# A change to a kernel

A Trainium2 kernel in raw Bass. Each change is traced through the code before it is run; then its result is given, and at the end why.

## The inputs

From the reference program:

~~~python
D_MODEL = 1024
BATCH = 1
SEQ = 1024
DEPTH = 2
DEC_BATCH = 8
DEC_SEQ = 8
PAST_LEN = 8192
PAGE_SIZE = 128
GLA_HEADS = 4
GLA_DK = 32
GLA_DV = 64
GLA_WIDTH = GLA_HEADS * GLA_DV
GLA_LOWRANK = 16
GLA_GATE_TAU = 16.0
GLA_CHUNK = 32
LRU_WIDTH = 256
LRU_BLOCKS = 4
LRU_BLOCK_W = LRU_WIDTH // LRU_BLOCKS
CONV_WIDTH = 4
LRU_C = 8.0
MLA_HEADS = 8
MLA_NOPE = 64
MLA_ROPE = 32
MLA_V = 64
MLA_WIDTH = MLA_HEADS * MLA_V
MLA_Q_LORA = 256
MLA_KV_LORA = 128
ROPE_THETA = 10000.0
ATTN_Q_BLOCK = 128
MIX_WIDTH = GLA_WIDTH + LRU_WIDTH + MLA_WIDTH
D_FF = -(-8 * D_MODEL // (3 * 256)) * 256
DEEPNORM_ALPHA = (2.0 * DEPTH) ** 0.25
DEEPNORM_BETA = (8.0 * DEPTH) ** -0.25
IN_SIZES = (GLA_HEADS * GLA_DK, GLA_HEADS * GLA_DK, GLA_WIDTH, GLA_WIDTH, GLA_LOWRANK,
            LRU_WIDTH, LRU_WIDTH, MLA_Q_LORA, MLA_KV_LORA, MLA_ROPE)
IN_COLS = sum(IN_SIZES)
kernel_name = 'hybrid_gla_rglru_mla_deepnorm_adaln_step'
~~~

The reference program's inputs, by name, type and shape:

~~~text
x_prompt: float32 [1, 1024, 1024]
x_sample: float32 [8, 8, 1024]
c_prompt: float32 [1, 1024]
c_sample: float32 [8, 1024]
state_gla: float32 [2, 8, 4, 32, 64]
state_lru: float32 [2, 8, 256]
state_conv: float32 [2, 8, 3, 256]
cache_ckv: float32 [2, 640, 128, 128]
cache_krope: float32 [2, 640, 128, 32]
page_table: int32 [8, 64]
ln_in_g: float32 [1024]
ln_in_b: float32 [1024]
w_ada: float32 [2, 1024, 6144]
b_ada: float32 [2, 6144]
w_in: float32 [2, 1024, 1712]
gla_w_gate: float32 [2, 16, 128]
gla_b_gate: float32 [2, 128]
gla_norm_g: float32 [2, 64]
lru_conv_w: float32 [2, 4, 256]
lru_conv_b: float32 [2, 256]
lru_w_a: float32 [2, 4, 64, 64]
lru_b_a: float32 [2, 256]
lru_w_x: float32 [2, 4, 64, 64]
lru_b_x: float32 [2, 256]
lru_lambda: float32 [2, 256]
mla_q_norm_g: float32 [2, 256]
mla_w_uq: float32 [2, 256, 8, 96]
mla_kv_norm_g: float32 [2, 128]
mla_w_uk: float32 [2, 128, 8, 64]
mla_w_uv: float32 [2, 128, 8, 64]
w_out: float32 [2, 1024, 1024]
ln1_g: float32 [2, 1024]
ln1_b: float32 [2, 1024]
ffn_w_gu: float32 [2, 1024, 5632]
ffn_w_down: float32 [2, 2816, 1024]
ln2_g: float32 [2, 1024]
ln2_b: float32 [2, 1024]
~~~

## The kernel

This version passes the check below. Parts that the changes do not touch are left out, as marked.

~~~python
from contextlib import ExitStack
import numpy as np
import concourse.bass as bass
from concourse import mybir
F32 = mybir.dt.float32
BF16 = mybir.dt.bfloat16
F32R = mybir.dt.float32r
I32 = mybir.dt.int32
ALU = mybir.AluOpType
ACT = mybir.ActivationFunctionType
AX = mybir.AxisListType
P = 128
D = 1024
KD = D // P
DEPTH = 2
assert DEPTH == 2
TP = 1024
SB, ST = 8, 8
TS = SB * ST
T = TP + TS
# ... lines 21 to 26 stand in the diff
TAU = 16.0
GC = 32
LRU_C = 8.0
H, NOPE, ROPE, VD = 8, 64, 32, 64
HALF = ROPE // 2
QL, L = 256, 128
ROPE_THETA = 10000.0
DFF = 2816
NF = DFF // P
ALPHA = (2.0 * DEPTH) ** 0.25
SCALE = (NOPE + ROPE) ** -0.5
NEG = -1e30
NPG = PAST // PAGE
KT_N = PAST // P
NCH = 4
CT = 768
CA = 512
CB = LOWRANK + QL + L + ROPE
B_DQ, B_KV, B_KR = LOWRANK, LOWRANK + QL, LOWRANK + QL + L
Q_ADA, Q_LN1G, Q_LN1B, Q_LN2G, Q_LN2B = 0, 48, 56, 64, 72
Q_CW, Q_CB, Q_BA, Q_BX, Q_LAM, Q_N = 80, 88, 90, 92, 94, 96
M_SH1, M_SC1, M_G1, M_SH2, M_SC2, M_G2 = 0, 8, 16, 24, 32, 40
C_ID, C_GP, C_LP, C_MP, C_GS, C_LS, C_MS, C_BD = 0, 128, 388, 516, 644, 780, 844, 908
C_CM, C_ONE, C_SM, C_RT, C_RC, C_CS, C_RM, C_SEL, C_II, C_N = 1164, 1292, 1420, 1932, 2220, 3308, 3820, 3828, 3837, 3901
def up(n):
    return -(-n // 32) * 32
def rows(blk):
    return P if blk < SMP else TS
def constants(n_phys):
    c = np.zeros((P, C_N), np.float32)
    c[:, C_ID:C_ID + P] = np.eye(P)
    i = np.arange(P)
    for n, ch, g, l, m in ((P, GC, C_GP, C_LP, C_MP), (TS, ST, C_GS, C_LS, C_MS)):
        t = i[:n]
        same = t[:, None] // ch == t[None, :] // ch
        tri = same & (t[:, None] <= t[None, :])
        ref = same & (t[:, None] % ch <= ch // 2 - 1)
        c[:n, g:g + n] = (tri * 1.0 - ref * 1.0) / TAU
        c[:n, g + n:g + 2 * n] = tri / TAU
        c[:n, g + 2 * n:g + 2 * n + n // ch] = (t[:, None] // ch == np.arange(n // ch)[None, :]) / TAU
        c[:n, l:l + n] = (same & (t[:, None] > t[None, :])) / TAU
        c[:n, m:m + n] = tri
    for h in range(H_GLA):
        c[DK * h:DK * h + DK, C_BD + DV * h:C_BD + DV * h + DV] = 1.0
    c[:, C_CM:C_CM + P] = np.where(i[:, None] < i[None, :], NEG, 0.0)
    c[:, C_ONE:C_ONE + P] = 1.0
    ks = np.arange(TS)
# ... lines 74 to 92 left out
def build(nc, a, out, n_phys):
    ctx = ExitStack()
    with ctx:
        base0 = -(-nc.sbuf_base // 64) * 64
        def at(name, off, shape, dt=F32):
            return nc.alloc_sbuf_tensor_at(name, shape, dt, offset=base0 + off)[:]
# ... lines 99 to 117 left out
        TMPF = at("ffn_sample_tmp", o, [P, 2, TS]); o += up(2 * TS * 4)
        KRT = at("kr_sampleT", o, [ROPE, TS]); o += up(TS * 4)
        o_small = o
# ... lines 121 to 129 left out
        TOKA = at("gv_gg", o, [P, NBLK, CA]); o += up(NBLK * CA * 4)
# ... lines 131 to 143 left out
        def sem(name):
            s = held[-1].enter_context(nc.semaphore(name))
            taken.append(s.num)
# ... lines 147 to 157 left out
        def run(stage, *args):
            with ExitStack() as own:
                held.append(own)
# ... lines 161 to 175 left out
        def group_norm(name, zr, g_col, b_col, sh, sc, added, beside=False, md=None):
# ... lines 177 to 197 left out
            def back(pe, g, c):
                t0, w = GROUPS[g]
# ... lines 200 to 237 left out
            def keep(eng, par, g, c):
                t0, w = GROUPS[g]
# ... lines 240 to 256 left out
                        back(pe, g, c)
            def on_act(act, g, step):
                if g == 0 and step == 4:
                    act.wait_ge(xd, 1)
                if step < 3:
                    root(act, 3 * g + step)
                if 1 <= step <= 3:
                    norm(act, 3 * g + step - 1)
                if step >= 4:
                    keep(act, 0, g, 2 * (step - 4))
            def on_dve(dve, lk, g, step):
                if step < 3:
                    stats(dve, lk, 3 * g + step)
                if 1 <= step <= 3:
                    scale(dve, lk, 3 * g + step - 1)
                if step >= 4:
                    keep(dve, 1, g, 2 * (step - 4) + 1)
            def params(dve):
                dve.tensor_scalar(PRM[:, g_col:g_col + 16], PRM[:, g_col:g_col + 16], ALPHA, None, ALU.mult).then_inc(xd, 1)
                dve.wait_ge(xd, 1)
            def samples(dve):
                hs = HT[:, :, TP:T].rearrange("p c (b t) -> p c b t", b=SB)
                xs = XT[:, :, TP:T].rearrange("p c (b t) -> p c b t", b=SB)
                dve.wait_ge(ea, 12)
                dve.wait_ge(ed, 12)
                dve.tensor_tensor(hs, xs, bc(ADA[:, sc:sc + KD, 1:9], ST), ALU.mult).then_inc(pm, 1)
                dve.wait_ge(pm, 1)
                ins = dve.tensor_tensor(hs, hs, bc(ADA[:, sh:sh + KD, 1:9], ST), ALU.add)
                if md is not None:
                    ins.then_inc(md[1], 1)
            def last_kept(eng):
                eng.wait_ge(ea, 12)
                eng.wait_ge(ed, 12)
            return on_pe, on_act, on_dve, params, samples, last_kept
        def modulate_prompt(eng, c, sh, sc):
            i, o = XT[:, c, 0:TP], HT[:, c, 0:TP]
            s, b = ADA[:, sc + c, 0:1], ADA[:, sh + c, 0:1]
            if eng is nc.scalar or c % 2 == 0:
                eng.activation(o, i, ACT.Identity, bias=b, scale=s)
            else:
                eng.tensor_scalar(o, i, s, b, ALU.mult, ALU.add)
        def modulate_samples(eng, done, sh, sc):
            for c in range(KD):
                hs = HT[:, c, TP:T].rearrange("p (b t) -> p b t", b=SB)
                xs = XT[:, c, TP:T].rearrange("p (b t) -> p b t", b=SB)
                eng.tensor_tensor(hs, xs, bc(ADA[:, sc + c, 1:9], ST), ALU.mult).then_inc(done, 1)
            eng.wait_ge(done, KD)
# ... lines 304 to 311 stand in the diff
            if wp < w:
                tmp = tmp[:, c % 2, :]
                lk(eng.tensor_tensor(tmp.rearrange("p (b t) -> p b t", b=SB),
                                     ps[:, wp:w].rearrange("p (b t) -> p b t", b=SB),
                                     bc(ADA[:, gate + c, 1:9], ST), ALU.mult))
                ins = eng.tensor_tensor(XT[:, c, TP:T], XT[:, c, TP:T], tmp, ALU.add)
            ins.then_inc(done, 1)
        def three_passes(pe, o, wh, wl, xh, xl, first, last):
            wh, wl, xh, xl = (v.bitcast(F32R) for v in (wh, wl, xh, xl))
            pe.matmul(o, wh, xh, start=first, stop=False)
            pe.matmul(o, wh, xl, start=False, stop=False)
            return pe.matmul(o, wl, xh, start=False, stop=last)
        def ada_vectors(eng, done, ps, n_m):
            eng.tensor_tensor(ADA[:, 0:n_m], ps[:, 0:n_m * 9].rearrange("p (m n) -> p m n", n=9),
                              bc(PRM[:, Q_ADA:Q_ADA + n_m], 9), ALU.add).then_inc(done, 1)
            eng.wait_ge(done, 1)
            for m in (M_SC1, M_SC2)[0:1 if n_m <= M_SC2 else 2]:
                eng.tensor_scalar(ADA[:, m:m + 8, :], ADA[:, m:m + 8, :], 1.0, 1.0 / ALPHA, ALU.add,
                                  ALU.mult).then_inc(done, 1)
        def of(name, at=None):
            v = a[name] if name in a else out[name]
            names = "abcdefg"[:len(v.shape) - 1]
            return v[bass.ds(layer[0] if at is None else at, 1)].rearrange(f"o {' '.join(names)} -> (o {names[0]}) {' '.join(names[1:])}")
        layer = [None]
        NA1 = 4
        o = r1 + up(NBLK * D * 4)
        WADA = at("w_ada_first", o, [P, NA1, 4, KD, P]); o += NA1 * 4 * KD * P * 4
        AV1 = at("ada_rows_first", o, [P, NA1, 512]); o += NA1 * 512 * 4
        assert o <= end
        def ada_quarter(pe, acc, src, k):
            j = k % 4
            return pe.matmul(acc[32 * j:32 * j + 9], CTT[:, k, :], src, start=(k < 4), stop=(k >= 4))
        WAN = at("w_ada_pair", o_ht + 4 * T * 4, [P, 2, 2, KD, P])
        AEV = at("ada_rows", (end - 1024) // 32 * 32, [P, 256])
        ADA_PAIRS, ADA_BLK = 24, 3
        def ada_row(m):
            return None if m < M_G1 else DEPTH - 1 - layer[0]
        def ada_load(eng, pairs, s_aw, s_aa):
            for q, p in enumerate(pairs):
                if q >= 2:
                    eng.wait_ge(s_aa, q - 1)
                eng.dma_start(WAN[:, q % 2], of("w_ada", ada_row(2 * p))[2 * p:2 * p + 2].rearrange(
                    "m p k n -> p m k n")).then_inc(s_aw[q % 2], 16)
        def ada_turn(pe, p):
            for m in (2 * p, 2 * p + 1):
                ins = pe.matmul(bank(7)[:, m * 9:m * 9 + 9], AEV[:, (m % 2) * P:(m % 2) * P + P],
                                CST[:, C_SEL:C_SEL + 9], start=True, stop=True)
# ... lines 359 to 384 left out
        o_thi = (o_small, o_in + 2 * KD * P * 4, o_in + 3 * KD * P * 4)
# ... lines 386 to 388 left out
        KRN = at("kr_turned", o_small + KD * P * 4, [P, NBLK, ROPE])
        assert o_small + KD * P * 4 + NBLK * ROPE * 4 <= r1
# ... lines 391 to 398 left out
        def stage_in():
# ... lines 400 to 402 left out
            s_ev = (sem("in_read_act"), sem("in_read_dve"))
            items = [("B", b, 0) for b in range(NBLK)] + [("A", b, 0) for b in range(NBLK)]
            GT0, NT = len(items), 6
            items += [("T", m, n) for m in range(NT) for n in range(3)]
# ... lines 407 to 412 left out
            with nc.Block() as block:
                @block.sync
                def _(sp):
# ... lines 416 to 418 left out
                    sp.dma_start(PRM[:, 0:Q_ADA + M_G1], of("params")[:, 0:Q_ADA + M_G1]).then_inc(s_p, 16)
                    sp.dma_start(PRM[:, Q_ADA + M_G1:Q_ADA + 48],
                                 of("params", ada_row(M_G1))[:, Q_ADA + M_G1:Q_ADA + 48]).then_inc(s_p, 16)
# ... lines 422 to 435 left out
                def _(pe):
                    def part(g, k):
                        kind, i, n = items[g]
                        first, last = k == 0, k == KD - 1
                        if kind == "T":
                            t0, w = GROUPS[n]
# ... lines 442 to 454 left out
                    for g in range(8, len(items)):
                        kind, i, n = items[g]
                        pe.wait_ge(s_ev[g % 2], (g - 8) // 2 + 1)
# ... lines 458 to 464 left out
                def read(eng, par, g):
# ... lines 466 to 471 left out
                    kind, i, n = items[g]
                    eng.wait_ge(s_mm, g + 1)
                    ps = bank(g % 8)
                    if kind == "A":
                        ins = put(TOKA[0:rows(i), i, :], ps[0:rows(i), 0:CA])
                    elif kind == "B":
                        ins = put(TOKB[0:rows(i), i, :], ps[0:rows(i), 0:CB])
                    else:
                        t0, w = GROUPS[n]
                        wp = min(t0 + w, TP) - t0
                        if i == 0:
                            ins = put(GQT[:, t0:t0 + w], ps[:, 0:w], DK ** -0.5)
                        elif i == 1:
                            ins = put(GKT[:, t0:t0 + w], ps[:, 0:w])
                        elif i >= 4:
                            eng.wait_ge(s_mn, 1)
                            ins = put(LG[:, i - 4, t0:t0 + w], ps[:, 0:w])
                        else:
                            ins = put(LXP[:, i - 2, 3 + t0:3 + t0 + wp], ps[:, 0:wp])
                            if wp < w:
                                ins = put(LXS[:, i - 2, :, 3:3 + ST],
                                          ps[:, wp:w].rearrange("p (b t) -> p b t", b=SB))
                    ins.then_inc(s_ev[par], 1)
                @block.scalar
                def _(act):
# ... lines 497 to 499 left out
                    def latent_squares(step):
                        if step == 0:
                            act.wait_ge(s_mz, 1)
                            act.wait_ge(s_ev[0], NBLK - NBLK // 2)
                            act.wait_ge(s_ev[1], NBLK // 2)
# ... lines 505 to 522 left out
                    for g in range(len(items)):
# ... lines 524 to 531 left out
                def _(dve):
# ... lines 533 to 536 left out
                    def kr_rope():
# ... lines 538 to 542 left out
                        dve.wait_ge(s_ev[0], NBLK - NBLK // 2)
                        dve.wait_ge(s_ev[1], NBLK // 2)
# ... lines 545 to 550 left out
                    def latent_norm(g):
# ... lines 552 to 563 left out
                        for blk in {27: range(0, 5), 29: range(5, NBLK)}.get(g, ()):
# ... lines 565 to 577 left out
                    for g in range(len(items)):
# ... lines 579 to 593 left out
        o = o_small
# ... lines 595 to 620 left out
        GN = at("gla_norm_g", o_small + 2880, [P, DV])
        assert o_small + 2880 + 256 <= r1
# ... lines 623 to 628 left out
        def stage_gla():
# ... lines 630 to 656 left out
            with nc.Block() as block:
# ... lines 658 to 677 left out
                def _(pool):
# ... lines 679 to 701 left out
                    gate = TOKA[:, :, 256:512].rearrange("p b (h v) -> p b h v", h=H_GLA)
                    for h in range(H_GLA):
                        ins = pool.tensor_tensor(gate[:, :, h, :], gate[:, :, h, :],
# ... lines 705 to 712 left out
                def _(pe):
# ... lines 714 to 792 left out
                    def lru_gates(c, w):
                        pe.wait_ge(s_xc, c + 1)
                        for i, (t0, n) in enumerate(GROUPS):
# ... lines 796 to 832 left out
                def turned(eng, copy, par, done):
                    for g in range(par, len(turns), 2):
# ... lines 835 to 837 left out
                        copy(HT[:, c, b0 * P:b0 * P + w], bank(g % 3)[:, 0:w]).then_inc(done, 1)
                @block.scalar
                def _(act):
# ... lines 841 to 852 left out
                    for g in range(len(GCHUNKS)):
                        v, ps = gate_tmp(g)
                        act.wait_ge(s_gp, g + 1)
                        ins = act.activation(v, ps, ACT.Abs)
# ... lines 857 to 899 left out
                    def sigmoids(c, w):
                        dst, b = ((LR[:, c], Q_BA), (LI[c], Q_BX))[w]
                        for i, (t0, n) in enumerate(GROUPS):
# ... lines 903 to 1119 left out
        HP = H // 2
# ... lines 1121 to 1137 left out
        RTMP = at("rope_tmp", o_small, [P, 384])
        NM = at("mla_neg_max", o_small + 1536, [P, 2])
        SUMS = at("mla_sums", o_small + 1568, [P, 4])
        def stage_mla_prompt():
# ... lines 1142 to 1157 left out
            QORD = (7, 0, 6, 1, 5, 2, 4, 3)
            def probs(i):
                return (PRS if i // 2 % 2 else PRL)[:, i % 2]
            items = [(hp, qb, f) for hp in range(HP) for qb in QORD for f in range(2)]
            NI, PER = len(items), 2 * SMP
# ... lines 1163 to 1167 left out
            for hp in range(1, HP):
                for j in range(NPJ):
                    pj_at.setdefault((hp - 1) * PER + 5 + j, []).append((hp, j))
# ... lines 1171 to 1175 left out
            def before(i):
                return max([x for x in range(i) if pbank(x) == pbank(i)], default=None)
            tb = []
            t_of = {}
            for i, (hp, qb, f) in enumerate(items):
                for j0 in range(0, qb + 1, 4):
                    t_of.setdefault(i, []).append(len(tb))
                    tb.append((i, j0, min(4, qb + 1 - j0)))
            def blocks(g):
                return range(4 * g, min(4 * g + 4, NBLK))
            with nc.Block() as block:
# ... lines 1187 to 1199 left out
                def _(pool):
# ... lines 1201 to 1207 left out
                    for n, i in enumerate(on_pool):
                        hp, j = order[i]
                        _, g, f = proj[j]
                        t0, w = GROUPS[g]
# ... lines 1212 to 1224 left out
                def _(pe):
# ... lines 1226 to 1246 left out
                    def project(i):
# ... lines 1248 to 1254 left out
                        ps = bank(pbank(i))
                        if kind == "q":
                            t0, w = GROUPS[n]
                            for k in range(2):
                                ins = pe.matmul(ps[:, 0:w], WUQ[:, k, 2 * hp + f, :], QNT[:, k, t0:t0 + w],
                                                start=(k == 0), stop=(k == 1))
                        elif kind == "k":
                            ins = pe.matmul(ps, (WUK0, WUK1)[hp // 2][:, (hp % 2) * P:(hp % 2) * P + P],
                                            CKT[:, n * 512:n * 512 + 512], start=True, stop=True)
                        else:
                            pe.wait_ge(s_pa, hp * NPJ + proj.index(("q", 2, f)) + 1)
                            ins = pe.matmul(ps[:, 0:TS], WUKT[:, 2 * hp + f, :], QT[0:NOPE, 2 * (hp % 2) + f, TP:T],
                                            start=True, stop=True)
                        ins.then_inc(s_pj, 1)
                    def scores(i):
                        hp, qb, f = items[i]
# ... lines 1271 to 1299 left out
                    def values(m):
                        hp, qb, _ = items[2 * m]
# ... lines 1302 to 1323 left out
                    for i in range(NI + 6):
                        if i < NI:
                            scores(i)
                        for blk in v_at.get(i, ()):
# ... lines 1328 to 1333 left out
                        for hp, j in pj_at.get(i, []):
# ... lines 1335 to 1344 left out
                def turned(eng, copy, g):
                    kind, i, c = turns[g]
                    eng.wait_ge(s_t, g + 1)
                    ps = bank(g % 8)
                    t0 = 4 * i * P
                    w = min(512, T - t0)
                    if kind == "w":
                        ins = copy(WUKT[:, 4 * i:4 * i + 4, :].rearrange("p h k -> p (h k)"), ps[0:NOPE, :])
                    elif kind == "k" and i == 2:
                        ins = copy(KRT, ps[0:ROPE, 0:w])
                    elif kind == "k":
                        ins = copy(KT[64:96, 0, t0:t0 + w], ps[0:ROPE, 0:w])
                    elif kind == "c":
                        ins = copy(CKT[:, t0:t0 + w], ps[:, 0:w])
                    else:
                        ins = copy(QNT[:, c, t0:t0 + w], ps[:, 0:w])
                    return ins
                def scores_item(i):
                    return (items[i][1] + 1) * P
                @block.scalar
                def _(act):
                    for g in t_act:
                        turned(act, act.copy, g).then_inc(s_ta, 1)
                    def read(i):
# ... lines 1369 to 1371 left out
                        ps = bank(pbank(i))
                        if hp >= 2 and j == 0:
                            act.wait_ge(s_sc, (hp - 1) * PER)
                        if kind == "q":
                            t0, w = GROUPS[n]
                            ins = act.copy(QT[0:NOPE, 2 * (hp % 2) + f, t0:t0 + w], ps[0:NOPE, 0:w])
                        elif kind == "k":
                            ins = act.copy(KT[0:NOPE, 2 * (hp % 2), n * 512:n * 512 + 512], ps[0:NOPE, :])
                        else:
                            ins = act.copy(QLAT[:, :, 2 * hp + f, :], ps[:, 0:TS].rearrange("p (b t) -> p b t", b=SB))
                        ins.then_inc(s_pa, 1)
                    def keep(m):
                        hp, qb, _ = items[2 * m]
# ... lines 1385 to 1397 left out
                    for i in range(NI):
# ... lines 1399 to 1408 left out
                        for blk in v_at.get(i, ()):
                            if blk % 2 == 0:
                                v_kept(blk)
                        for hp, j in pj_at.get(i, []):
# ... lines 1413 to 1417 left out
                def _(dve):
# ... lines 1419 to 1422 left out
                    def read(i):
# ... lines 1424 to 1428 left out
                        ps = bank(pbank(i))
                        if hp >= 2 and j == 0:
                            dve.wait_ge(s_sc, (hp - 1) * PER)
                        if kind == "k":
                            dve.tensor_copy(KT[0:NOPE, 2 * (hp % 2) + 1, n * 512:n * 512 + 512],
                                            ps[NOPE:P, :]).then_inc(s_pd, 1)
                            return
                        t0, w = GROUPS[n]
# ... lines 1437 to 1441 left out
                        dve.tensor_tensor(QT[64:96, s, t0:t0 + w], ps[64:96, 0:w],
                                          CST[64:96, C_RC + t0:C_RC + t0 + w], ALU.mult)
                        dve.tensor_tensor(RTMP[64:96, 0:w], ps[96:128, 0:w],
# ... lines 1445 to 1467 left out
                    for i in range(NI + 3):
# ... lines 1469 to 1474 left out
                        for blk in v_at.get(i, ()):
                            if blk % 2:
                                v_kept(blk)
                        for hp, j in pj_at.get(i, []):
# ... lines 1479 to 1495 left out
        o = o_small
# ... lines 1497 to 1508 left out
        def stage_mla_sample():
# ... lines 1510 to 1527 left out
            with nc.Block() as block:
# ... lines 1529 to 1642 left out
                def key_group(eng, copy, s, i, done):
# ... lines 1644 to 1649 left out
                    copy(dst, src).then_inc(done, 1)
                def probs_turned(eng, copy, s, y, done):
# ... lines 1652 to 1654 left out
                    copy(PDT[:, s % 2, y].rearrange("p i k -> p (i k)"), bank(5 + y)).then_inc(done, 1)
# ... lines 1656 to 1710 left out
                    for i in D_GROUPS:
                        key_group(dve, dve.tensor_copy, 0, i, s_kd)
                    for s in range(NS):
                        maximum(s)
                        if s + 1 < NS:
                            for i in D_GROUPS:
                                key_group(dve, dve.tensor_copy, s + 1, i, s_kd)
                        if s:
                            accumulate(s - 1)
                        probs_turned(dve, dve.tensor_copy, s, 0, s_pd)
                    accumulate(NS - 1)
                    dve.wait_ge(s_fp, 1)
                    lk(dve.tensor_copy(HMX[:, 0, :], bank(0)[0:SB, 0:P]))
                    lk(dve.tensor_tensor(HMX[:, 1, 0:64], HMX[:, 0, 0:64], HMX[:, 0, 64:P], ALU.min))
                    dve.tensor_tensor(HMX[:, 2].rearrange("p (f q) -> p f q", f=2),
                                      HMX[:, 1, 0:64].unsqueeze(1).to_broadcast([SB, 2, 64]),
                                      HMX[:, 0].rearrange("p (f q) -> p f q", f=2), ALU.subtract).then_inc(s_f, 1)
                    dve.wait_ge(s_fw, 1)
                    dve.tensor_tensor(FND[:, 1, :], LTD, FND[:, 0, :], ALU.mult).then_inc(s_f, 1)
                    dve.wait_ge(s_fp, 3)
                    lk(dve.reciprocal(FND[:, 1, :], bank(2)[:, 0:SB]))
                    lk(dve.tensor_tensor(FND[:, 0, :], FND[:, 0, :], FND[:, 1, :], ALU.mult))
                    dve.tensor_tensor(ACC, ACC, bc(FND[:, 0, :], L), ALU.mult).then_inc(s_f, 1)
                    dve.wait_ge(s_fo, 1)
                    dve.tensor_copy(OLT.rearrange("p b h t -> p (b h t)"), bank(5)).then_inc(s_fk, 1)
                    for h in range(H):
                        dve.wait_ge(s_w, h + 1)
                        r = 64 * (h % 2)
                        dve.tensor_copy(HT[r:r + 64, 4 + h // 2, TP:T], bank(h % 4)[r:r + 64, 0:TS]).then_inc(s_wc, 1)
        PARTS = [(0, 6), (6, 12), (12, 17), (17, NF)]
        NKU = 6
        NSW = 3
        o = r1
        MXH, MXL = at("mix_hi", o, [P, KD, T]), at("mix_lo", o_ht, [P, KD, T])
        HH, HL = at("h_hi", o, [P, KD, T]), at("h_lo", o_ht, [P, KD, T]); o += up(KD * T * 4)
        WOR, WOL = at("w_out", o, [P, KD, KD, P]), at("w_out_lo", o, [P, KD, KD, P])
        WRAW, WLO = at("w_ffn", o, [P, NSW, KD, P]), at("w_ffn_lo", o, [P, NSW, KD, P])
        o_woh = (end - KD * D * 4) // 64 * 64
        WOH = at("w_out_hi", o_woh, [P, KD, KD, P])
        o_whi = o_woh + (KD - NSW) * D * 4
        WHI = at("w_ffn_hi", o_whi, [P, NSW, KD, P])
        o_u = o + NSW * D * 4
        UT, UL = at("ffn_act", o_u, [P, NKU, T]), at("ffn_act_lo", o_u, [P, NKU, T]); o_u += NKU * T * 4
        UHR = at("ffn_act_hi", o_u, [P, NKU, T]); o_u += NKU * T * 4
        assert o_u <= o_whi
        o += KD * D * 4
        TMPR = at("sample_tmp", o, [P, 2, TS]); o += 2 * TS * 4
# ... lines 1758 to 1764 stand in the diff
        WDH = at("w_down_hi", r1 + 3 * D * 4 + 4 * NKL * P * 4, [P, 4, NKL, P])
        assert 3 * D * 4 + 8 * NKL * P * 4 <= KD * T * 4
        LAST_ORDER = (0, 5, 6, 1, 2, 7, 4, 3)
        LN1_LAST = {0: (0, 1), 1: (2,), 2: (3,), 3: (4, 5), 4: (6, 7)}
        def uh(k):
            return UHR[:, NKU - 1 - k]
        def stage_out_ffn():
            s_ow = [sem(f"w_out_{k}_in") for k in range(KD)]
            s_om, s_ev = sem("out_group_done"), sem("out_added")
            s_xh, s_xl, s_oh, s_ol = (sem(x) for x in ("mix_rounded", "mix_rest", "w_out_rounded", "w_out_rest"))
            s_md = (sem("h_modulated_act"), sem("h_modulated_dve"))
            s_w = [sem(f"w_ffn_{i}_in") for i in range(NSW)]
            s_w0, s_wt = sem("w_tail_0_in"), [sem(f"w_tail_{c}_in") for c in range(4, KD)]
            s_wh, s_wl, s_hh, s_hl = (sem(x) for x in ("w_ffn_rounded", "w_ffn_split", "h_rounded", "h_split"))
            s_mm, s_sl, s_um, s_uh, s_ul, s_dv = (sem(x) for x in (
                "ffn_group_in_psum", "silu_done", "u_product", "u_rounded", "u_split", "down_added"))
            og = [(c, n) for n in range(2) for c in range(KD)] + [(c, 2) for c in LAST_ORDER]
            pieces = []
            for f0, f1 in PARTS:
                for f in range(f0, f1):
                    pieces += [("g", f, f0, KD, (0, 1, 2)), ("u", f, f0, KD, (0, 1, 2))]
                if f1 < NF:
                    pieces += [("d", c, f0, f1 - f0, (0, 1, 2)) for c in range(KD)]
            IL = len(pieces)
            f0 = PARTS[-1][0]
            pieces += [("d", c, f0, NKL, (n,)) for n in range(3) for c in range(KD)]
            NPC, NLD = len(pieces), IL + KD
# ... lines 1792 to 1797 stand in the diff
                return bank(g % 8 if g < KD else g % 4)
            def out_added(eng, n):
                eng.wait_ge(s_ev, KD * (n + 1))
            def weights(i):
                if i < IL or IL < i < IL + 4:
                    slot, nk = (i if i < IL else i - 1) % NSW, pieces[i][3]
                    return WRAW[:, slot, 0:nk], WLO[:, slot, 0:nk], WHI[:, slot, 0:nk]
                if i == IL:
                    return [v[:, 0:NKL * P].rearrange("p (k n) -> p k n", n=P)
                            for v in (UT[:, NKU - 1], UL[:, NKU - 1], uh(NKU - 1))]
                return [v[:, i - IL - 4] for v in (WDR, WDL, WDH)]
            def arrival(i):
                if i < IL or IL < i < IL + 4:
                    r_ = i if i < IL else i - 1
                    return s_w[r_ % NSW], 16 * (r_ // NSW + 1)
                return (s_w0, 16) if i == IL else (s_wt[i - IL - 4], 16)
            def added(eng, n):
                eng.wait_ge(s_dv, (len(PARTS) - 1) * 3 * KD + (n + 1) * KD)
            ln1_pe, ln1_act, ln1_dve, ln1_params, ln1_samples, ln1_kept = group_norm(
                "ln1", ZG, Q_LN1G, Q_LN1B, M_SH2, M_SC2, out_added, beside=True, md=s_md)
            ln_pe, ln_act, ln_dve, ln_params, ln_samples, _ = group_norm(
                "ln2", ZF, Q_LN2G, Q_LN2B, M_SH1, M_SC1, added)
            home_of = [g % 4 if g < NE or g >= GL + KD else (g - NE + 4) % 8 for g in range(len(gg))]
            home = [bank(b) for b in home_of]
            reader = {"g": s_sl, "u": s_um, "d": s_dv}
            seen, number = {"g": 0, "u": 0, "d": 0}, []
            silu_of = {}
            updated, due = {}, []
            for i, n in gg:
                kind, c = pieces[i][0:2]
                seen[kind] += 1
# ... lines 1829 to 1835 stand in the diff
            for g in range(len(gg)):
                free.append(number[held_by[home_of[g]]] if home_of[g] in held_by else None)
                held_by[home_of[g]] = g
            with nc.Block() as block:
                @block.sync
                def _(sp):
                    for k in range(KD):
                        sp.dma_start(WOR[:, :, k, :], of("w_out")[:, k].rearrange("p (c n) -> p c n", n=P)
                                     ).then_inc(s_ow[k], 16)
                    for i, (kind, c, f0, nk, _) in enumerate(pieces[:NLD]):
                        if i < NSW:
                            sp.wait_ge(s_om, 2 * KD + 2 * i + 2)
                        elif i >= IL + 4:
                            sp.wait_ge(s_mm, ends[IL - 1])
                        elif i > IL:
                            sp.wait_ge(s_mm, ends[min(i - 1 - NSW, IL - 1)])
                        else:
                            sp.wait_ge(s_mm, ends[min(i, IL - 1) - NSW])
                        if kind == "d":
                            src = a["w_down"][bass.ds(layer[0], 1), c, :, f0:f0 + nk]
                        else:
                            src = a["w_gu"][bass.ds(layer[0], 1), 2 * c + (kind == "u")]
                        sp.dma_start(weights(i)[0], src.rearrange("o p k n -> (o p) k n")).then_inc(arrival(i)[0], 16)
                @block.tensor
                def _(pe):
                    def part(g, k):
                        c, n = og[g]
                        t0, w = GROUPS[n]
                        return three_passes(pe, out_home(g)[:, 0:w], WOH[:, c, k, :], WOL[:, c, k, :],
                                            MXH[:, k, t0:t0 + w], MXL[:, k, t0:t0 + w], k == 0, k == KD - 1)
                    for k in range(KD):
                        pe.wait_ge(s_xl, k + 1)
                        pe.wait_ge(s_ol, k + 1)
                        for g in range(8):
                            ins = part(g, k)
                            if k == KD - 1:
                                ins.then_inc(s_om, 1)
                    for g in range(KD, len(og)):
                        n, at_ = divmod(g, KD)
                        pe.wait_ge(s_ev, g - KD + 1 if g < KD + 4 else g - 3)
                        for k in range(KD):
                            ins = part(g, k)
                        ins.then_inc(s_om, 1)
                        for step in LN_BESIDE[n][at_]:
# ... lines 1880 to 1886 stand in the diff
                            pe.wait_ge(*free[g])
                        elif g < 4:
                            pe.wait_ge(s_ev, 2 * KD + 4 + g + 1)
                        else:
                            ln1_kept(pe)
                        if n == 0:
                            pe.wait_ge(s_wl, i + 1)
                        for k in range(nk):
                            if i == 0:
                                pe.wait_ge(s_hl, KD * n + k + 1)
                            if kind == "d" and c == 0:
                                pe.wait_ge(s_ul, 3 * (f0 + k) + n + 1)
                            xh, xl = (uh(k), UL[:, k]) if kind == "d" else (HH[:, k], HL[:, k])
                            ins = three_passes(pe, home[g][:, 0:w], wh[:, k], wl[:, k],
                                               xh[:, t0:t0 + w], xl[:, t0:t0 + w], k == 0, k == nk - 1)
                        ins.then_inc(s_mm, 1)
                        for step in LN1_LAST.get(g, ()):
                            ln1_pe(pe, 2, step)
                        for step in LN_BESIDE[n][c] if i >= NLD else ():
                            ln_pe(pe, n - 1, step)
                    for step in range(8):
                        ln_pe(pe, 2, step)
                def order(split, group, ln1, h_parts, ln):
                    for g, (i, n) in enumerate(gg):
                        group(g, i, n)
                        for step in LN1_LAST.get(g, ()):
                            ln1(2, step)
                        if g == max(LN1_LAST):
                            h_parts(2)
                        if NE < g < NE + NSW:
                            split(g - NE + 2)
                        if n == 0 and i >= NSW and i + 2 < NLD:
                            split(i + 2)
                        for step in LN_BESIDE[n][pieces[i][1]] if i >= NLD else ():
                            ln(n - 1, step)
                    for step in range(8):
                        ln(2, step)
                @block.scalar
                def _(act):
                    def split(i):
                        raw, _, wh = weights(i)
                        act.wait_ge(*arrival(i))
                        act.copy(wh.bitcast(F32R), raw).then_inc(s_wh, 1)
                    def h_rounded(n):
                        t0, w = GROUPS[n]
                        act.wait_ge(s_md[0], 4 * (n + 1))
                        act.wait_ge(s_md[1], 4 * (n + 1) + (n == 2))
                        for k in range(KD):
# ... lines 1935 to 1941 stand in the diff
                                act.wait_ge(s_um, 3 * (f - 1) + n + 1)
                            act.activation(SGT[:, n, 0:w], home[g][:, 0:w], ACT.Silu).then_inc(s_sl, 1)
                        elif kind == "u":
                            act.wait_ge(s_um, 3 * f + n + 1)
                            act.copy(uh(f - f0)[:, t0:t0 + w].bitcast(F32R),
                                     UT[:, f - f0, t0:t0 + w]).then_inc(s_uh, 1)
                    for k in range(KD):
                        act.copy(MXH[:, k].bitcast(F32R), HT[:, k]).then_inc(s_xh, 1)
                        act.wait_ge(s_ow[k], 16)
                        act.copy(WOH[:, :, k, :].bitcast(F32R), WOR[:, :, k, :]).then_inc(s_oh, 1)
                    for g in range(KD, len(og)):
                        n, at_ = divmod(g, KD)
                        if g == 2 * KD:
                            h_rounded(0)
                        for step in LN_BESIDE[n][at_]:
                            ln1_act(act, n - 1, step)
                        if n == 2 and at_ in (3, 5, 7):
                            split((at_ - 3) // 2)
                    h_rounded(1)
                    order(split, group, lambda n, step: ln1_act(act, n, step), h_rounded,
                          lambda n, step: ln_act(act, n, step))
                @block.vector
                def _(dve):
                    lk, lk2 = chain(dve, "out_dve"), chain(dve, "ffn_dve")
                    ln1_params(dve)
                    ln_params(dve)
                    def split(i):
                        raw, wl, wh = weights(i)
                        dve.wait_ge(s_wh, i + 1)
                        dve.tensor_tensor(wl.bitcast(F32R), raw, wh, ALU.subtract).then_inc(s_wl, 1)
                    def h_rest(n):
                        t0, w = GROUPS[n]
                        if n == 2:
                            ln1_samples(dve)
                        for k in range(KD):
# ... lines 1977 to 2005 stand in the diff
                        dve.wait_ge(s_oh, k + 1)
                        dve.tensor_tensor(WOL[:, :, k, :].bitcast(F32R), WOR[:, :, k, :], WOH[:, :, k, :],
                                          ALU.subtract).then_inc(s_ol, 1)
# ... lines 2009 to 2015 stand in the diff
                            ln1_dve(dve, lk, n - 1, step)
                        if n == 2 and at_ in (3, 5, 7):
                            split((at_ - 3) // 2)
                    h_rest(1)
                    order(split, group, lambda n, step: ln1_dve(dve, lk, n, step), h_rest,
                          lambda n, step: ln_dve(dve, lk2, n, step))
                    ln_samples(dve)
        CROW = at("c_rows", o_ht, [9, D])
        SROW = at("silu_rows", o_ht + D * 4, [9, D])
        def stage_start():
            s_cr, s_id, s_ln, s_sel, s_pt, s_ap, s_rest = (sem(x) for x in (
                "c_rows_in", "identity_in", "ln_in_params_in", "selectors_in", "page_rows_in", "ada_params_in", "consts_in"))
            s_x = [sem(f"x_{blk}_in") for blk in range(NBLK)]
            s_w = [sem(f"w_ada_{j}_in") for j in range(NA1)]
            s_eps, s_cv, s_cp, s_ct, s_z = (sem(x) for x in (
                "eps_ready", "c_silu", "c_in_psum", "c_turned", "ada_banks_zero"))
            s_acc, s_row, s_done, s_add = (sem(x) for x in (
                "ada_rows_in_psum", "ada_rows_kept", "ada_turned", "ada_ready"))
            st, sq, rs, nm = (sem("ln_in" + x) for x in ("_mean_var", "_std", "_rstd", "_row_done"))
            tb, ea, ed, xd, pm = (sem("ln_in" + x) for x in (
                "_back_in_psum", "_back_act", "_back_dve", "_params", "_modulated"))
            gg = [(c, n) for c in range(KD) for n in range(3)]
            STAGES = [(0, 8), (8, 16), (16, 24)]
            def back_bank(g):
                return bank(5 + g % 3)
            def keep(eng, g, f):
                c, n = gg[g]
                t0, w = GROUPS[n]
                eng.wait_ge(tb, g + 1)
                f(XT[:, c, t0:t0 + w], back_bank(g)[:, 0:w], PRM[:, Q_LN1G + c:Q_LN1G + c + 1],
                  PRM[:, Q_LN1B + c:Q_LN1B + c + 1]).then_inc((ea, ed)[g % 2], 1)
            with nc.Block() as block:
                @block.sync
                def _(sp):
                    sp.dma_start(CROW, a["c_rows"]).then_inc(s_cr, 16)
                    sp.dma_start(CST[:, 0:P], a["consts"][:, 0:P]).then_inc(s_id, 16)
                    sp.dma_start(PRM[:, Q_LN1G:Q_LN1G + 16], a["ln_in"]).then_inc(s_ln, 16)
                    for blk in range(NBLK):
                        src = a["x_prompt"][blk * P:blk * P + P, :] if blk < SMP else a["x_sample"]
                        sp.dma_start(Z[0:rows(blk), blk, :], src).then_inc(s_x[blk], 16)
                    sp.dma_start(CST[:, C_SEL:C_N], a["consts"][:, C_SEL:C_N]).then_inc(s_sel, 16)
                    for j in range(NA1):
                        sp.dma_start(WADA[:, j], a["w_ada"][DEPTH - 1, 4 * j:4 * j + 4].rearrange(
                            "m p k n -> p m k n")).then_inc(s_w[j], 16)
                    sp.dma_start(PRM[:, Q_ADA:Q_ADA + 48], a["params"][DEPTH - 1, :, Q_ADA:Q_ADA + 48]).then_inc(s_ap, 16)
                    sp.dma_start(IBASE, a["idx_base"]).then_inc(s_pt, 16)
# ... lines 2062 to 2097 left out
                def _(pe):
# ... lines 2099 to 2110 left out
                    def back(g):
                        c, n = gg[g]
                        t0, w = GROUPS[n]
# ... lines 2114 to 2221 left out
def kernel(**inputs):
    import concourse.bacc as bacc
    from concourse.bass_utils import run_bass_kernel_spmd
    x = {k: np.asarray(v) for k, v in inputs.items()}
# ... lines 2226 to 2286 left out
    for k, v in arrays.items():
# ... lines 2288 to 2290 left out
    for k, shape in outs.items():
# ... lines 2292 to 2306 left out
~~~

## The check

Each version is built for the chip and then run in the instruction-level simulator with its race detector on. The run must end, and the outputs must be finite and agree with the reference within bounds. A version can fail by a data race, a semaphore race, a deadlock, NaN or inf, wrong values, a read of memory that it has not written, or a refusal by the build. The simulator fills memory that was never written with NaN and refuses most reads of bytes that still belong to an earlier tile.

## Change 1, to the kernel above

~~~diff
--- before.py
+++ after.py
@@ -21,6 +21,7 @@
 NBLK = 9
 SMP = NBLK - 1
 GROUPS = [(0, 384), (384, 384), (768, 320)]
+WIDE = [(0, 256), (256, 416), (672, 416)]
 PAST, PAGE = 8192, 128
 H_GLA, DK, DV = 4, 32, 64
 LOWRANK = 16
@@ -304,8 +305,8 @@
             for c in range(KD):
                 hs = HT[:, c, TP:T].rearrange("p (b t) -> p b t", b=SB)
                 eng.tensor_tensor(hs, hs, bc(ADA[:, sh + c, 1:9], ST), ALU.add).then_inc(done, 1)
-        def residual(eng, lk, done, tmp, ps, c, n, gate):
-            t0, w = GROUPS[n]
+        def residual(eng, lk, done, tmp, ps, c, span, gate):
+            t0, w = span
             wp = min(t0 + w, TP) - t0
             ins = eng.scalar_tensor_tensor(XT[:, c, t0:t0 + wp], ps[:, 0:wp], ADA[:, gate + c, 0:1],
                                            XT[:, c, t0:t0 + wp], ALU.mult, ALU.add)
@@ -1758,7 +1759,7 @@
         o_zg = o_woh - 3 * D * 4
         ZG = at("ln1_rows", o_zg, [P, 3, D])
         assert o <= o_zg and o_u - 3 * T * 4 >= o_woh and o_u - 2 * NKU * T * 4 + 5 * T * 4 <= o_zg
-        SGT = at("silu_tmp", o_small, [P, 3, 384])
+        SGT = at("silu_tmp", o_small, [P, 3, 416])
         ZF = at("ln2_rows", r1, [P, 3, D])
         NKL = NF - PARTS[-1][0]
         WDR, WDL = (at("w_down" + x, r1 + 3 * D * 4, [P, 4, NKL, P]) for x in ("", "_lo"))
@@ -1792,6 +1793,9 @@
             gg = [(i, n) for i in range(NSW) for n in range(2)] + [(i, 2) for i in range(NSW)]
             NE = 2 * NSW
             gg += [(i, n) for i in range(NSW, NPC) for n in pieces[i][4]]
+            OLD = 4
+            def span(i, n):
+                return WIDE[n] if OLD <= i < IL else GROUPS[n]
             ends = [max(g for g, u in enumerate(gg) if u[0] == i) + 1 for i in range(NPC)]
             GL = ends[IL - 1]
             def out_home(g):
@@ -1829,7 +1833,7 @@
                 number.append((reader[kind], seen[kind]))
                 if kind == "g":
                     silu_of[c, n] = seen[kind]
-                due.append(updated.get((c, n), 0) if kind == "d" else 0)
+                due.append(max((v for (x, _), v in updated.items() if x == c), default=0) if kind == "d" else 0)
                 if kind == "d":
                     updated[c, n] = seen[kind]
             held_by, free = {}, []
@@ -1880,7 +1884,7 @@
                             ln1_pe(pe, n - 1, step)
                     for g, (i, n) in enumerate(gg):
                         kind, c, f0, nk, ns = pieces[i]
-                        t0, w = GROUPS[n]
+                        t0, w = span(i, n)
                         wi = i if i < NLD else IL + c
                         _, wl, wh = weights(wi)
                         if free[g] is not None:
@@ -1935,7 +1939,7 @@
                             act.copy(HH[:, k, t0:t0 + w].bitcast(F32R), HT[:, k, t0:t0 + w]).then_inc(s_hh, 1)
                     def group(g, i, n):
                         kind, f, f0 = pieces[i][0:3]
-                        t0, w = GROUPS[n]
+                        t0, w = span(i, n)
                         if kind == "g":
                             act.wait_ge(s_mm, g + 1)
                             if f:
@@ -1977,29 +1981,29 @@
                             dve.wait_ge(s_hh, KD * n + k + 1)
                             dve.tensor_tensor(HL[:, k, t0:t0 + w].bitcast(F32R), HT[:, k, t0:t0 + w],
                                               HH[:, k, t0:t0 + w], ALU.subtract).then_inc(s_hl, 1)
-                    def rest(f, f0, n):
-                        t0, w = GROUPS[n]
+                    def rest(f, f0, i, n):
+                        t0, w = span(i, n)
                         u = UT[:, f - f0, t0:t0 + w]
                         dve.wait_ge(s_uh, 3 * f + n + 1)
                         dve.tensor_tensor(UL[:, f - f0, t0:t0 + w].bitcast(F32R), u, uh(f - f0)[:, t0:t0 + w],
                                           ALU.subtract).then_inc(s_ul, 1)
                     def group(g, i, n):
                         kind, c, f0 = pieces[i][0:3]
-                        t0, w = GROUPS[n]
+                        t0, w = span(i, n)
                         if kind == "u":
                             dve.wait_ge(s_mm, g + 1)
                             dve.wait_ge(s_sl, silu_of[c, n])
                             dve.tensor_tensor(UT[:, c - f0, t0:t0 + w], SGT[:, n, 0:w], home[g][:, 0:w],
                                               ALU.mult).then_inc(s_um, 1)
                             if n:
-                                rest(c, f0, n - 1)
+                                rest(c, f0, i, n - 1)
                             if n == 2:
-                                rest(c, f0, 2)
+                                rest(c, f0, i, 2)
                         elif kind == "d":
                             dve.wait_ge(s_mm, g + 1)
                             if due[g]:
                                 dve.wait_ge(s_dv, due[g])
-                            residual(dve, lk2, s_dv, TMPF, home[g], c, n, M_G2)
+                            residual(dve, lk2, s_dv, TMPF, home[g], c, span(i, n), M_G2)
                     for k in range(KD):
                         dve.wait_ge(s_xh, k + 1)
                         dve.tensor_tensor(MXL[:, k].bitcast(F32R), HT[:, k], MXH[:, k], ALU.subtract).then_inc(s_xl, 1)
@@ -2009,7 +2013,7 @@
                     for g, (c, n) in enumerate(og):
                         at_ = g % KD
                         dve.wait_ge(s_om, g + 1)
-                        residual(dve, lk, s_ev, TMPR, out_home(g), c, n, M_G1)
+                        residual(dve, lk, s_ev, TMPR, out_home(g), c, GROUPS[n], M_G1)
                         if g == 2 * KD:
                             h_rest(0)
                         for step in LN_BESIDE[n][at_] if n else ():
~~~

### Trace

1. Hunks in order.
 a. `WIDE = [(0, 256), (256, 416), (672, 416)]`: a second column split.
 b. `residual` takes `span` in place of `n`; it touches XT, PSUM, tmp and the done semaphore.
 c. `SGT` grows to `[P, 3, 416]` at `o_small`.
 d. `OLD = 4` and `span(i, n)`: WIDE for pieces 4 to IL-1, GROUPS otherwise.
 e. `due` becomes the maximum over all n of the same c (s_dv).
 f. PE matmuls take `span(i, n)`: HH, HL, uh, UL and the home banks.
 g. ACT `group` uses span: SGT and uh.
 h. DVE `rest`, `group` and the down residual use span: UT, UL, XT. `rest` gains `i`.
 i. The output projection residual passes `GROUPS[n]`.

2. Shapes. 256 + 416 + 416 = 1088 = T, and the starts 0, 256, 672 are contiguous. A 416-column fp32 output is 1664 bytes, inside one 2 KiB bank. `SGT` is 3·416·4 = 4992 bytes. The builder's `assert o_small + KD * P * 4 + NBLK * ROPE * 4 <= r1` gives r1 ≥ o_small + 4096 + 1152 = o_small + 5248, so SGT ends below r1.

3. `residual`. For WIDE n=2, `wp = min(672 + 416, 1024) - 672` = 352, leaving 64 sample columns, which is what `tmp` (TS = 64) holds. For n=1, 672 < 1024, so wp = w = 416. The printed body has no other use of `n`. With `GROUPS[n]` the projection call behaves as it did. Operands keep their memories and dtypes.

4. Which pieces are wide? Each f gives a "g" and a "u" piece: 0,1 for f=0; 2,3 for f=1; 4,5 for f=2. So f=0 and 1 use GROUPS, f=2 to 21 use WIDE. Down pieces of parts 0 to 2 have i < IL and are WIDE. The last part's down pieces start at i = IL and use GROUPS. There are therefore two changes of split: f=1 to f=2, and the last u piece to the last down pieces.

5. Do wide gate matmuls read HH/HL before they are written? The waits on s_hl stand only under `if i == 0`. gg runs (0,0),(0,1),(1,0),(1,1),(2,0),(2,1),(0,2),... so by g=6 PE has waited for s_hl up to 8·2+8 = 24, all three groups. Piece 4 comes later on the same queue, and HL follows HH through s_hh. Every column is ready.

6. SGT and the mixed split. ACT's gate at (f, n) waits s_um ≥ 3(f-1)+n+1, the last reader of slot n. The slot, not the column, is what is reused, so f=2 after f=1 is ordered. The u product waits `silu_of[c, n]` with the same i-kind of span on both sides (pieces 4 and 5 are both WIDE; 2 and 3 both GROUPS).

7. XT through `due`. First down part, c=0: n=0 has no predecessor, n=1 waits for the count of n=0, n=2 for that of n=1. Each names an earlier DVE increment, so no cycle. In the last part (c, 0) covers 0:384 and overlaps WIDE n=0 and n=1; the maximum is the n=2 count of the previous part, which is later than both. For the first part, ACT's LN1 writes to XT are covered because DVE ran `ln1_samples` at g=4, with `dve.wait_ge(ea, 12)` and `dve.wait_ge(ed, 12)`. The XT side closes.

8. LN2's `added` counts (3·3·8) + (n+1)·8. The final pieces are GROUPS with n outermost, so all c of group n are final when it passes.

9. Now the reads of uh/UL by down matmuls. PE waits, for c == 0 only, `pe.wait_ge(s_ul, 3 * (f0 + k) + n + 1)`. This counts pieces of the writer's split. Part 0: d c=0 n=0 reads 0:256. For f=0 written as GROUPS, count 1 covers 0:384. n=1 reads 256:672; count 2 covers 0:768. n=2 reads to 1088; count 3 covers all. For f=2 to 5 both sides are WIDE. Parts 1 and 2 are WIDE throughout. These hold.

10. Last part, f0 = 17, nk = 5. Writers are WIDE: `rest(21, ..., 0)` writes UL columns 0:256 and takes s_ul to 64; `rest` n=1 writes 256:672, s_ul 65; n=2, s_ul 66. The reader at i = IL, c=0, n=0 uses GROUPS: 0:384. At k=4 its wait is 3·21 + 0 + 1 = 64. Columns 256:384 of UL[:, 4] and uh(4) belong to count 65. Does another wait supply it?

11. Candidates. First, `free[g]` at g = GL: bank (g-NE+4)%8, so its previous holder is g = GL-8. The last six groups are g21 and u21, three each, so GL-8 is u20 n=1; its reader count is s_um ≥ 3·20+2 = 62. That says nothing of f=21. Second, `s_wl ≥ IL + 1`: `split(i + 2)` with i = IL-2 is issued by DVE at g21 n=0, before u21. That orders f=20 and earlier, not f=21. Third, PE's own order: u21 n=2 precedes this group on PE, but finishing a matmul does not order PE behind the DVE and ACT work that reads its bank. Nothing else stands between in the printed PE loop.

12. DVE's order at the end: product u21 n=1, `rest` n=0 (s_ul 64), then wait s_mm for u21 n=2, product n=2, `rest` n=1, `rest` n=2. ACT writes uh n=1 after s_um reaches 65, also independent of s_ul 64. So when s_ul is 64, PE may issue f=21's three passes over 0:384 while DVE's write of UL[256:672] is still ahead. The engines run independently except through semaphores, as the Trainium skill's architecture page states, so the read and write are unordered. The n=1 group likewise reads 384:768 with s_ul ≥ 65, while columns 672:768 come with 66.

13. Remaining places. UT slot reuse across parts: u6's product waits s_mm of its group, which PE finishes after the part 0 down matmuls, so that write is ordered. The last weights go to slot NKU-1 = 5, while part 3 uses slots 0 to 4. No deadlock is visible, since no wait count was raised beyond its producers.

14. Weighing. The missing order at the WIDE-to-GROUPS change is present on every schedule in terms of semaphores: the PE read of uh(4)/UL[:,4] columns 256:384 against ACT's and DVE's writes. Stale values from an earlier part could also reach the output, but the race detector would meet the unordered pair first. The forecast is a data race at the first down group of the last part.

Verdict before the run: it fails with a data race (chance of passing: 4 in 100).

### Result

The version failed with a data race.

~~~text
RaceCondition: Single-core race (core 0)
READ(ffn_act_hi_184) without proper synchronization with prior op WRITE(ffn_act_hi_184) which is Activation instruction #950, but this READ is only synchronized with Activation instructions through #949.
Prior Instruction I-16533 : ACT TensorCopy wait:S[u_product]>=65 out=[dt.float32r@ffn_act_hi_184_set+1344:[[6528, 128], [1, 416]]] in=[dt.float32@ffn_act_182_set+4608:[[6528, 128], [1, 416]]]  update:S[u_rounded]++1
Current Instruction I-15379 :  PE Matmult wait:S[u_split]>=64 out=[dt.float32@psum_set+1024:[[4096, 128], [1, 384]]] in=[dt.float32r@ffn_act_hi_184_set+1088:[[6528, 128], [1, 384]], dt.float32r@ffn_act_hi_184_set+512:[[6528, 128], [1, 128]]] start_tensor_calc=False stop_tensor_calc=False tile_size=(128, 128) tile_position=(0, 0) 
~~~

## Trying a fix

Steps 10 to 12 found it: PE's `u_split>=64` is `3 * 21 + 0 + 1`, while ACT's 416-column `ffn_act_hi` write, released by `u_product>=65`, needs count 65. Last-part groups n=0, 1, 2 need second, third and third counts.

~~~diff
--- before.py
+++ after.py
@@ -1900,5 +1900,5 @@
                                 pe.wait_ge(s_hl, KD * n + k + 1)
                             if kind == "d" and c == 0:
-                                pe.wait_ge(s_ul, 3 * (f0 + k) + n + 1)
+                                pe.wait_ge(s_ul, 3 * (f0 + k) + min(n + 1 + (i >= IL), 3))
                             xh, xl = (uh(k), UL[:, k]) if kind == "d" else (HH[:, k], HL[:, k])
                             ins = three_passes(pe, home[g][:, 0:w], wh[:, k], wl[:, k],
~~~

With the patch, columns 0:384 wait for WIDE count 65, and 384:768 and 768:1088 for 66. DVE raises `s_ul` only after `s_uh`, so both `uh` and `UL` are covered. The producers depend on u21 groups that PE issued earlier, so no cycle appears, and `min` keeps the final wait at 66. No memory is added. What could still fail is the larger `SGT` or a left-out line that assumes the old split. Chance of passing: 88 in 100.

The patched version passed the check.

The patched version passed; it was not run on a chip. It cures the fault: for each n of the last part, the c == 0 group now waits for the WIDE count that covers its last column, and the other c follow it in PE's queue. For n=0 that gives up the overlap with the second split of f=21. For n=1 the raised count restates an order that the bank waits already supply. Both column splits stay, no other place needs mending, and the larger `SGT` was never tested alone.

## Why change 1 failed

The deciding rule comes from the code: a semaphore count stands for the columns its writer covered, and the reader's columns must lie inside them unless another wait orders the rest. Before the change, `GROUPS` on both sides gave count n+1 of each f exactly the columns that group n read. On a chip, engines synchronise only through semaphores (the Trainium skill's architecture page), so the hazard is real there; stale data on a chip was not run.

The trace in hindsight. The forecast before the run was right. Steps 10 to 12 decided it.

Step 12 is false in "The n=1 group likewise reads 384:768 with s_ul ≥ 65". The counts are right, but the read is not likewise unordered. That group is g = GL+8, on bank g % 4. Groups GL to GL+7 hold all eight banks, so `free[g]` is an `s_dv` count of one of them, and DVE adds it after `rest` of n=2, which waited for `s_uh` 66.

Step 13 is too wide in "The last weights go to slot NKU-1 = 5": in `weights`, only piece IL goes there, the next three go to the `WRAW` slots and the last four to `WDR`. Its point that part 3 uses slots 0 to 4 stands.

The failing run names only the `uh` pair. It does not report the `UL` pair; the patched version passed with one wait that covers both.

To carry over. When a change gives producers and consumers different column splits at some piece, recompute for each consumer group which producer count covers its last column, at each piece where the split changes. Then look for bank or other waits that already supply the order.
